# A change to a kernel

A Trainium2 kernel in raw Bass. Each change is traced through the code before it is run; then its result is given, and at the end why.

## The inputs

From the reference program:

~~~python
D_MODEL = 1024
BATCH = 1
SEQ = 512
DEPTH = 1
DEC_BATCH = 8
DEC_SEQ = 4
PAST_LEN = 4096
PAGE_SIZE = 128
HEAD_DIM = 64
Q_BLOCK = 128
NSA_HEADS = 8
NSA_KV_GROUPS = 2
NSA_HPG = NSA_HEADS // NSA_KV_GROUPS
CMP_LEN = 32
CMP_STRIDE = 16
CMP_HIDDEN = 2 * HEAD_DIM
SLC_LEN = 64
SLC_TOPN = 16
SLC_Q_BLOCK = 64
NSA_WIN = 512
FORCE_BONUS = 1.0e4
RWKV_HEADS = 8
RWKV_W = RWKV_HEADS * HEAD_DIM
R_DECAY = 64
R_ICLR = 64
R_GATE = 128
SHIFT_W = 3 * RWKV_W + R_DECAY + R_ICLR + R_GATE
GN_EPS = 64e-5
DIL_CONFIGS = ((128, 1), (512, 4), (2048, 16))
DIL_HPG = 4
DIL_HEADS = DIL_HPG * len(DIL_CONFIGS)
DIL_W = DIL_HEADS * HEAD_DIM
FF_HIDDEN = -(-8 * D_MODEL // (3 * 256)) * 256
NSA_Q = NSA_HEADS * HEAD_DIM
NSA_KV = 2 * NSA_KV_GROUPS * HEAD_DIM
NSA_GATE = 3 * NSA_HEADS
IN_SPLITS = (NSA_Q, NSA_KV, NSA_KV, NSA_KV, NSA_GATE, SHIFT_W, DIL_W, DIL_W, DIL_W, 3 * D_MODEL)
IN_W = sum(IN_SPLITS)
DEEPNORM_ALPHA = (2 * DEPTH) ** 0.25
DEEPNORM_BETA = (8 * DEPTH) ** -0.25
~~~

The reference program's inputs, by name, type and shape:

~~~text
x_prompt: float32 [1, 512, 1024]
x_sample: float32 [8, 4, 1024]
cache_nsa_cmp: float32 [1, 320, 2, 2, 128, 64]
cache_nsa_slc: float32 [1, 320, 2, 2, 128, 64]
cache_nsa_win: float32 [1, 8, 2, 2, 512, 64]
state_rwkv: float32 [1, 8, 8, 64, 64]
state_rwkv_shift: float32 [1, 8, 1, 1792]
cache_dil0: float32 [1, 8, 2, 4, 128, 64]
cache_dil1: float32 [1, 8, 2, 4, 512, 64]
cache_dil2: float32 [1, 8, 2, 4, 2048, 64]
page_table: int32 [8, 32]
c_prompt: float32 [1, 1024]
c_sample: float32 [8, 1024]
w_ada: float32 [1, 1024, 6144]
b_ada: float32 [1, 6144]
w_in: float32 [1, 1024, 8472]
phi_w1: float32 [1, 2, 32, 64, 128]
phi_pe: float32 [1, 2, 32, 64]
phi_w2: float32 [1, 2, 128, 64]
rw_mu: float32 [1, 1792]
rw_w0: float32 [1, 512]
rw_w2: float32 [1, 64, 512]
rw_a0: float32 [1, 512]
rw_a2: float32 [1, 64, 512]
rw_g2: float32 [1, 128, 512]
rw_kk: float32 [1, 512]
rw_ka: float32 [1, 512]
rw_rk: float32 [1, 8, 64]
rw_gn_g: float32 [1, 512]
rw_gn_b: float32 [1, 512]
w_br_a: float32 [1, 512, 1024]
w_br_b: float32 [1, 512, 1024]
w_br_c: float32 [1, 256, 1024]
w_o: float32 [1, 1024, 1024]
ln1_g: float32 [1, 1024]
ln1_b: float32 [1, 1024]
ln2_g: float32 [1, 1024]
ln2_b: float32 [1, 1024]
w_ffn1: float32 [1, 1024, 5632]
w_ffn2: float32 [1, 2816, 1024]
~~~

## The kernel

This version passes the check below. Parts that the changes do not touch are left out, as marked.

~~~python
import math
from contextlib import ExitStack
import numpy as np
import concourse.bass as bass
from concourse import mybir
P = 128
D = 1024
KD = D // P
SEQ = 512
DB, DT = 8, 4
NS = DB * DT
NT = SEQ + NS
HN = NT // 2
# ... lines 14 to 20 left out
FF = 2816
ALPHA = 2.0 ** 0.25
GN_EPS = 64e-5
LN_EPS = 1e-5
# ... lines 25 to 43 left out
TILES = {}
# ... lines 45 to 58 left out
PROW = {}
_r = 0
for _n, _c in PROWS:
    PROW[_n] = _r
# ... lines 63 to 66 left out
class Chain:
    def __init__(self, eng, sem):
        self.eng, self.sem, self.n = eng, sem, 0
    def __call__(self, ins):
        ins.then_inc(self.sem, 1)
        self.n += 1
        self.eng.wait_ge(self.sem, self.n)
# ... lines 74 to 83 left out
def sb_maker(nc, ctx, phase):
    return lambda name, shape, dt=F32: ctx.enter_context(nc.sbuf_tensor(f"{phase}_{name}", shape, dt))
def ps_maker(nc, ctx, phase):
    return lambda name, shape: ctx.enter_context(nc.psum_tensor(f"{phase}_{name}", shape, F32))
def conditioning(nc, a, m):
    with ExitStack() as ctx:
        sem, sb, ps = (f(nc, ctx, "ada") for f in (sem_maker, sb_maker, ps_maker))
        xtok = sb("xtok", [P, 5, D])
        hT = sb("hT", [P, KD, NT])
        xT = sb("xT", [P, KD, NT])
# ... lines 94 to 102 left out
        loaded = sem("loaded")
# ... lines 104 to 106 left out
        vch, modulated, high, saved = sem("vch"), sem("modulated"), sem("high"), sem("saved")
# ... lines 108 to 132 left out
            def _(act):
                act.wait_ge(loaded, NLOAD)
                nc.scalar.activation(c9[:, :], c9[:, :], ACT.Silu).then_inc(silu, 1)
                act.wait_ge(modulated, 1)
                for k in range(KD):
                    nc.scalar.activation(m["hh"][:, k], hT[:, k], ACT.Copy).then_inc(high, 1)
# ... lines 139 to 165 left out
                dve.tensor_copy(m["prm"][:, :], psc[:, 0:NPROW]).then_inc(cev, 1)
# ... lines 167 to 178 left out
                chain(dve.tensor_scalar(m["modT"][:, KD:2 * KD, :], m["modT"][:, KD:2 * KD, :], 1.0, None, ALU.add))
# ... lines 180 to 199 left out
        r = dve.tensor_tensor(m["modT"][:, t0 + 4 * j:t0 + 4 * j + 4, :],
                              turned.rearrange("p (i j c) -> p j i c", i=4, j=4)[:, j, :, 0:1 + DB],
                              m["prm"][:, PROW["b_ada"] + t0 + 4 * j:PROW["b_ada"] + t0 + 4 * j + 4]
                              .unsqueeze(2).to_broadcast([P, 4, 1 + DB]), ALU.add)
# ... lines 204 to 213 left out
def split_high(eng, hi, x):
    return eng.tensor_copy(hi, x)
def split_low(eng, lo, x, hi):
    return eng.tensor_tensor(lo, x, hi.bitcast(F32), ALU.subtract)
def split_product(pe, out, w, x, first, last):
    parts = ((w[0], x[0]), (w[0], x[1]), (w[1], x[0]))
    for n, (l, r) in enumerate(parts):
        for h in range(2):
            i = pe.matmul(out[:, h, 0:HN], l, r[:, h * HN:(h + 1) * HN], start=(first and n == 0), stop=(last and n == 2))
    return i
# ... lines 224 to 226 left out
        first = min(heads, key=lambda x: (x[0], x[1]))
# ... lines 228 to 240 left out
        sem, sb, ps = (f(nc, ctx, "inp") for f in (sem_maker, sb_maker, ps_maker))
# ... lines 242 to 244 left out
        of = lambda name: [n for n, x in enumerate(self.tiles) if 0 <= x[1] - TILE0[name] < TILES[name]]
        self.shift, self.gates = of("pb"), of("ga")
# ... lines 247 to 250 left out
        self.wh, self.wl = sb("wh", [P, 2, KD, P], F32R), sb("wl", [P, 2, KD, P], F32R)
# ... lines 252 to 255 left out
        self.acc = ps("acc", [P, 2, 512])
        self.tb = ps("tb", [P, 512])
        self.loaded = [sem(f"w{i}") for i in range(self.NW)]
        self.high, self.low, self.done, self.evac, self.turned, self.kept, self.sig = (
            sem(s) for s in ("high", "low", "done", "evac", "turned", "kept", "sig"))
        self.stored = [sem(f"st{i}") for i in range(3)]
# ... lines 262 to 264 left out
        self.ch = sem("ch")
    def at(self, n, k=0.0):
# ... lines 267 to 282 left out
        for n, (c, t, rows) in enumerate(self.tiles):
# ... lines 284 to 317 left out
        ident, acc, o = self.m["ident"], self.acc, self.o
# ... lines 319 to 335 left out
        for n, (c, t, rows) in enumerate(self.tiles):
# ... lines 337 to 390 left out
        for n, (c, t, rows) in enumerate(self.tiles):
# ... lines 392 to 406 left out
    def vector(self, dve):
        for n, (c, t, rows) in enumerate(self.tiles):
            yield self.at(n - 1, -0.4) if n else self.at(0) - 0.9
            dve.wait_ge(self.high, n + 1)
            split_low(dve, self.wl[:, n % 2, :, 0:rows], self.w[:, n % self.NW, :, 0:rows], self.wh[:, n % 2, :, 0:rows]).then_inc(self.low, 1)
# ... lines 412 to 418 left out
    for g, (win, _) in enumerate(DIL):
# ... lines 420 to 425 left out
        rows = TM[SEQ + b * DT:SEQ + (b + 1) * DT]
# ... lines 427 to 432 left out
        for g, (win, _) in enumerate(DIL):
# ... lines 434 to 442 left out
    for name, w, heads, rows, cut in (("dil2", 2048, 8, 1, 28), ("dil1", 512, 8, 4, 4), ("win", 512, 4, 4, 4), ("dil0", 128, 8, 16, 1)):
        src = a["cache_nsa_win" if name == "win" else f"cache_{name}"][0].rearrange("b v h t d -> (b v h) (t d)")
        dst = a[f"o_{name}_s"][0].rearrange("b v h t d -> (b v h) (t d)")
# ... lines 446 to 451 left out
    first, last = 15, len(proj.tiles) - 2
    for i, (dst, src) in enumerate(pieces):
# ... lines 454 to 457 left out
def head_sums(pe, out, ones, x, ready=None):
# ... lines 459 to 461 left out
def halves(ap):
    return ap.rearrange("p (h c) -> p h c", h=2)
# ... lines 464 to 472 left out
class Mixer:
    def __init__(self, nc, a, m, ctx, proj):
        sem, sb, ps = (f(nc, ctx, "rw") for f in (sem_maker, sb_maker, ps_maker))
# ... lines 476 to 478 left out
        self.omka, self.eps = sb("omka", [P, 4]), sb("eps", [P, 1])
# ... lines 480 to 482 left out
        self.ld, self.av, self.tmp, self.cum = (sb(n, [P, 4, P]) for n in ("ld", "av", "tmp", "cum"))
# ... lines 484 to 493 left out
        self.S = sb("S", [P, 4, HD])
        self.X1, self.U = sb("X1", [P, 512]), sb("U", [P, 512])
        self.sq = sb("sq", [P, 4, P])
        flat = lambda x: x.rearrange("p h c -> p (h c)")
# ... lines 498 to 502 left out
        self.B, self.C, self.D = ps("B", [P, 2, 512]), ps("C", [P, 2, 512]), ps("D", [P, 512])
        self.uses = 0
        self.pach, self.sach, self.nach = (sem(n) for n in ("pach", "sach", "nach"))
        self.consts, self.sht, self.ch, self.free = (sem(n) for n in ("consts", "sht", "ch", "free"))
        self.pbl, self.mixed, self.squashed, self.lora, self.lorad, self.squares, self.summed, self.rooted = (
            sem(n) for n in ("pbl", "mixed", "squashed", "lora", "lorad", "squares", "summed", "rooted"))
        self.bonused, self.bsum, self.cumd, self.exps, self.final, self.turned, self.tkept = (
            sem(n) for n in ("bonused", "bsum", "cumd", "exps", "final", "turned", "tkept"))
# ... lines 511 to 513 left out
        self.s0, self.x1, self.x1k, self.osp, self.ok, self.u, self.uk, self.sd, self.sk, self.od, self.oadd, self.cch = (
            sem(n) for n in ("s0", "x1", "x1k", "osp", "ok", "u", "uk", "sd", "sk", "od", "oadd", "cch"))
        self.mean, self.cen, self.var, self.std, self.gated, self.normed, self.nch, self.back, self.fin, self.fink = (
            sem(n) for n in ("mean", "cen", "var", "std", "gated", "normed", "nch", "back", "fin", "fink"))
    at = staticmethod(lambda h: (slice((h % 2) * 64, (h % 2) * 64 + 64), h // 2))
    pos = staticmethod(lambda h: (h % 2) * 4 + h // 2)
    def rows(self, name):
        return self.m["prm"][:, PROW[name]:PROW[name] + 4]
# ... lines 522 to 573 left out
        m, D, xm = self.m, self.D, self.xm
# ... lines 575 to 619 left out
        nc, D, m = self.nc, self.D, self.m
# ... lines 621 to 662 left out
        m, D, xm, pbt, tmp, kk, kp, bb = self.m, self.D, self.xm, self.pbt, self.tmp, self.kk, self.kp, self.bb
        prm = m["prm"]
# ... lines 665 to 737 left out
        pos, at = self.pos, self.at
# ... lines 739 to 800 left out
        split = lambda x: x.rearrange("p (a f) c -> p a f c", a=2)
# ... lines 802 to 837 left out
        pos, at, C, S = self.pos, self.at, self.C, self.S
# ... lines 839 to 907 left out
    def state_vector(self, dve):
        C, S = self.C, self.S
# ... lines 910 to 931 left out
        m, D, ones = self.m, self.D, self.m["headones"]
# ... lines 933 to 995 left out
    def __init__(self, nc, a, m, ot, sem, sb):
        self.a, self.out, self.ot = a, m["sample_state_out"], ot
        self.S = sb("sS", [P, self.HR, HD])
        self.tmp = sb("stmp", [P, self.HH, HD])[:, :, :]
        self.qs = sb("sq_", [P, DT, 6, HD])
        self.q = [self.qs[:, t] for t in range(DT)]
        self.vs = sb("vs", [P, DT, self.HR])
        self.sa = sb("sa", [P, self.HR])
        self.o = sb("o", [P, DT, self.HR])
        self.loaded, self.ch, self.done, self.back = (sem(s) for s in ("sloaded", "sch", "sdone", "sback"))
# ... lines 1006 to 1060 left out
        sem, sb = (f(nc, ctx, "rws") for f in (sem_maker, sb_maker))
# ... lines 1062 to 1066 left out
            def _(sp):
                weave(proj.sync(sp), mix.sync(sp))
                proj.finish(sp)
                sp.wait_ge(m["prompt_state_out"], 16)
            @block.tensor
            def _(pe):
                weave(proj.tensor(pe), mix.prepare_tensor(pe), mix.chunk_tensor(pe), mix.state_tensor(pe), mix.norm_tensor(pe))
            @block.scalar
            def _(act):
                weave(proj.scalar(act), mix.prepare_scalar(act), mix.chunk_scalar(act), mix.state_scalar(act), mix.norm_scalar(act))
            @block.vector
            def _(dve):
                weave(proj.vector(dve), mix.prepare_vector(dve), mix.chunk_vector(dve), mix.state_vector(dve), mix.norm_vector(dve),
                      mix.sample.vector(dve, PROLOGUE + 2, 10))
            @block.gpsimd
            def _(pool):
                weave(mix.pool(pool), shift_caches(pool, proj, a, m["copied"]))
class Compression:
# ... lines 1085 to 1087 left out
        sem, sb, ps = (f(nc, ctx, "cmp") for f in (sem_maker, sb_maker, ps_maker))
        self.nc, self.a, self.m = nc, a, m
        self.work = [(s, c) for s in range(DB - 1) for c in range(4)] + [(s, c) for c in range(4) for s in (DB, DB - 1)]
        self.steps = [w for w, (s, c) in enumerate(self.work) if s < DB]
        self.nhalf = lambda s: 2 if s < DB else 1
        self.rows = lambda s: P if s < DB else SEQ // 16
# ... lines 1094 to 1104 left out
        first = sb("R", [P, 4, 2, 1024])
# ... lines 1106 to 1114 left out
        self.pT = ps("pT", [P, 4, 512])
# ... lines 1116 to 1232 left out
    def scalar(self, act):
        nc = self.nc
        def high(w):
            if w >= 2:
                act.wait_ge(self.hd, w - 1)
            for k, at, x in self.keep_at(w):
                act.wait_ge(self.turned, k + 1)
                nc.scalar.activation(self.RTh[at], x, ACT.Copy).then_inc(self.high, 1)
# ... lines 1241 to 1243 left out
        for w in range(len(self.steps)):
# ... lines 1245 to 1254 left out
            nc.scalar.activation(self.hid[:, w % 2, 0:nw], self.pH[:, w % 2, 0:nw], ACT.Gelu_apprx_tanh,
                                 bias=self.hc[:, c // 2:c // 2 + 1]).then_inc(self.act, 1)
    def vector(self, dve):
        m, pt = self.m, self.pt
        ch = Chain(dve, self.ix)
# ... lines 1260 to 1280 left out
        def low(k, at, x):
            dve.wait_ge(self.high, k + 1)
            split_low(dve, self.RTl[at], x, self.RTh[at]).then_inc(self.kept, 1)
# ... lines 1284 to 1313 left out
class Dilated:
    NK = 129
    PIECE = 43
    NB = 3
    def __init__(self, nc, a, m, ctx, cmp):
# ... lines 1319 to 1341 left out
    def load(self, eng, i):
        g, v, p = self.order[i]
        a, done = self.a, self.here[i % self.NB]
# ... lines 1345 to 1349 left out
        for h in range(4):
            if g > 0 and p == 2:
                eng.dma_start(buf[NS * h:NS * (h + 1), self.NK - 1 - n0, :], a["TM"][SEQ:NT, c + h * HD:c + (h + 1) * HD]).then_inc(done, 16)
            for t in range(DT):
                dst = buf[NS * h + t:NS * (h + 1):DT]
# ... lines 1355 to 1363 left out
    def sync(self, sp):
# ... lines 1365 to 1379 left out
        last = len(self.order) - self.NB + 1
# ... lines 1381 to 1397 left out
    def tensor(self, pe):
        m, cmp = self.m, self.cmp
        yield -2
        pe.wait_ge(self.fl, 16)
        pe.wait_ge(cmp.pek, 1)
        for n in range(6):
            i = pe.transpose((cmp.pH if n < 4 else cmp.pK)[0:NS, 1, (n % 4) * P:(n % 4 + 1) * P], self.qf[:, n, :], m["ident"][:, :])
        i.then_inc(self.qtr, 1)
        pe.wait_ge(self.qk, 2)
        yield 50
        pe.wait_ge(self.fin, 1)
        pe.wait_ge(cmp.ok, len(cmp.steps))
        pe.transpose(cmp.pK[0:HD, 0, 0:P], self.oo[:, :], m["ident"][:, :]).then_inc(self.ft, 1)
    def scalar(self, act):
        nc, s, st = self.nc, self.s, self.st
        for g in range(3):
            yield self.at(self.order.index((g, 0, 2)), 1.7)
            act.wait_ge(self.sx, g + 1)
            nc.scalar.activation(s[:, g, :], s[:, g, :], ACT.Exp, bias=st[:, 0, g:g + 1], accum_out=st[:, 1, g:g + 1]).then_inc(self.ex, 1)
        yield self.at(len(self.order), -0.2)
        act.wait_ge(self.sx, 4)
        nc.scalar.activation(st[:, 3, :], st[:, 0, :], ACT.Exp, scale=-1.0, bias=self.tot[:, 0:1]).then_inc(self.ex, 1)
        yield 50
        qA = prompt_tiles(self.m)["qA"]
        act.wait_ge(self.m["queries_in"], 32)
        nc.scalar.activation(qA, qA, ACT.Copy, scale=HD ** -0.5).then_inc(self.m["queries_scaled"], 1)
    def vector(self, dve):
# ... lines 1425 to 1432 left out
        for i, (g, v, p) in enumerate(self.order):
# ... lines 1434 to 1439 left out
            if v == 0:
# ... lines 1441 to 1443 left out
                dve.sem_inc(self.used, 1)
# ... lines 1445 to 1448 left out
            else:
# ... lines 1450 to 1453 left out
                dve.sem_inc(self.used, 1)
# ... lines 1455 to 1481 left out
def compress_and_dilate(nc, a, m):
    with ExitStack() as ctx:
        cmp = Compression(nc, a, m, ctx)
        dil = Dilated(nc, a, m, ctx, cmp)
        with nc.Block() as block:
            @block.sync
            def _(sp):
                cmp.sync(sp)
                dil.sync(sp)
            @block.gpsimd
            def _(pool):
                cmp.pool(pool)
            @block.tensor
            def _(pe):
                weave(cmp.tensor(pe), dil.tensor(pe))
            @block.scalar
            def _(act):
                weave(cmp.scalar(act), dil.scalar(act))
# ... lines 1500 to 1587 stand in the diff
    with ExitStack() as ctx:
        sem, sb, ps = (f(nc, ctx, "mrg") for f in (sem_maker, sb_maker, ps_maker))
        w = sb("w", [P, 3, NB, P])
        wh, wl = sb("wh", [P, 2, NB, P], F32R), sb("wl", [P, 2, NB, P], F32R)
        xh, xl = sb("xh", [P, NB, NT], F32R), sb("xl", [P, NB, NT], F32R)
        mh, ml = sb("mh", [P, KD, NT], F32R), sb("ml", [P, KD, NT], F32R)
        gt = sb("gt", [P, 6, NT])
        t1 = sb("t1", [P, NT])
        t2 = sb("t2", [P, NT])
        acc = ps("acc", [P, 4, 2, 512])
        xloaded, xhigh, xlow, whigh, wlow, sig, done, used, ch, out, oused, merged = (
# ... lines 1599 to 1604 stand in the diff
        with nc.Block() as block:
            @block.sync
            def _(sp):
                def load(i):
# ... lines 1609 to 1611 left out
                    if i >= KD:
                        sp.dma_start(w[:, i % 3, 0:KD, :], a["w_o"][0].rearrange("(k p) n -> p k n", p=P)[:, :, n * P:(n + 1) * P]).then_inc(loaded[i % 3], 16)
                        return
                    at = 0
                    for name, _, nk in BR:
                        sp.dma_start(w[:, i % 3, at:at + nk, :],
                                     a[name][0].rearrange("(k p) n -> p k n", p=P)[:, :, n * P:(n + 1) * P]).then_inc(loaded[i % 3], 16)
                        at += nk
                def gates(n):
                    if n >= 2:
                        sp.wait_ge(used, 3 * (n - 1))
# ... lines 1623 to 1625 left out
                for n in range(KD):
                    load(n)
                    gates(n)
                    if n == 2:
                        for k in range(KD):
# ... lines 1631 to 1636 stand in the diff
                    act.wait_ge(loaded[i % 3], arrived(i))
                    if i >= 2:
                        act.wait_ge(done if i < KD + 2 else out, 3 * (i - 1) if i < KD + 2 else i - KD - 1)
                    nc.scalar.activation(wh[:, i % 2, 0:chunks(i)], w[:, i % 3, 0:chunks(i)], ACT.Copy).then_inc(whigh, 1)
                at = 0
                for _, src, nk in BR:
                    nc.scalar.activation(xh[:, at:at + nk, :], m[src][:, :, :], ACT.Copy).then_inc(xhigh, 1)
                    at += nk
                    if at == 4:
                        weights(0)
                for n in range(KD):
                    act.wait_ge(gl[n % 2], 48 * (n // 2 + 1))
                    nc.scalar.activation(gt[:, 3 * (n % 2):3 * (n % 2) + 3, :], gt[:, 3 * (n % 2):3 * (n % 2) + 3, :], ACT.Sigmoid).then_inc(sig, 1)
# ... lines 1650 to 1655 stand in the diff
                    at = 0
                    pe.wait_ge(wlow, n + 1)
                    for b, (_, src, nk) in enumerate(BR):
                        u = 3 * n + b
                        if n == 0:
                            pe.wait_ge(xlow, b + 1)
                        if u >= 4:
                            pe.wait_ge(used, u - 3)
                        for k in range(nk):
                            i = split_product(pe, acc[:, u % 4], (wh[:, n % 2, at + k], wl[:, n % 2, at + k]),
                                              (xh[:, at + k], xl[:, at + k]), k == 0, k == nk - 1)
                        i.then_inc(done, 1)
                        at += nk
                for n in range(KD):
                    pe.wait_ge(wlow, KD + n + 1)
                    pe.wait_ge(used, 3 * KD)
                    if n >= 4:
                        pe.wait_ge(oused, n - 3)
                    for k in range(KD):
                        if n == 0:
# ... lines 1676 to 1681 stand in the diff
                def weights(i):
                    dve.wait_ge(whigh, i + 1)
                    split_low(dve, wl[:, i % 2, 0:chunks(i)], w[:, i % 3, 0:chunks(i)], wh[:, i % 2, 0:chunks(i)]).then_inc(wlow, 1)
                at = 0
                for b, (_, src, nk) in enumerate(BR):
                    dve.wait_ge(xhigh, b + 1)
                    split_low(dve, xl[:, at:at + nk, :], m[src][:, :, :], xh[:, at:at + nk, :]).then_inc(xlow, 1)
                    at += nk
                    if b == 0:
                        weights(0)
                for n in range(KD):
# ... lines 1693 to 1697 left out
                    dve.wait_ge(done, u + 1)
                    c(dve.tensor_tensor(halves(t1[:, :]), ac(u), g(0), ALU.mult))
                    dve.sem_inc(used, 1)
                    dve.wait_ge(done, u + 2)
                    c(dve.tensor_tensor(halves(t2[:, :]), ac(u + 1), g(1), ALU.mult))
                    dve.sem_inc(used, 1)
                    c(dve.tensor_tensor(t1[:, :], t1[:, :], t2[:, :], ALU.add))
                    dve.wait_ge(done, u + 3)
                    c(dve.tensor_tensor(halves(t2[:, :]), ac(u + 2), g(2), ALU.mult))
                    dve.sem_inc(used, 1)
                    c(dve.tensor_tensor(t1[:, :], t1[:, :], t2[:, :], ALU.add))
# ... lines 1709 to 1722 stand in the diff
    PIECES += [(n, 2, k0, min(KD, NF - k0)) for n in range(KD) for k0 in range(0, NF, KD)]
    PER_N = -(-NF // KD)
    N1 = 2 * NF
# ... lines 1726 to 1752 stand in the diff
                    elif i == N1:
                        pe.wait_ge(used, NF)
                    elif k0 == 0 and t >= 4:
# ... lines 1756 to 1816 stand in the diff
    units = [(qt, "A", h) for qt in range(4) for h in range(8)] + [(qt, "C", h) for qt in range(4) for h in range(4)]
    NU = len(units)
    mod_at = [4 + l for l in range(KD)] + [17 + l for l in range(KD)]
    turn_at = [mod_at[KD - 1] + 3, mod_at[2 * KD - 1] + 3]
    outs = [(31, 0, 4), (33, 4, 4), (35, 8, 4), (38, 12, 4), (46, 16, 4), (53, 20, 4)]
    with ExitStack() as ctx:
        sem, sb, ps = (f(nc, ctx, "pat") for f in (sem_maker, sb_maker, ps_maker))
# ... lines 1824 to 1828 left out
        pT = sb("pT", [P, 2, 3, SEQ])
# ... lines 1830 to 1838 left out
        qs, sc, sr, sx, sxt, ex, ee, tr, tk, pv, oe, ch = (
            sem(n) for n in ("qs", "sc", "sr", "sx", "sxt", "ex", "ee", "tr", "tk", "pv", "oe", "ch"))
        wl = [sem(f"wl{i}") for i in range(4)]
# ... lines 1842 to 1862 left out
        with nc.Block() as block:
            @block.sync
            def _(sp):
                for buf, name in ((qC, "qc"), (kC, "kc")):
                    t = TILE0[name] * P
                    sp.dma_start(buf[:, :, :], a["PT"][t:t + 768, 0:SEQ].rearrange("(n p) t -> p n t", p=P)).then_inc(loadedC, 16)
                c = TM_COL["vc"]
                sp.dma_start(vC[:, :, :], a["TM"][0:SEQ, c:c + 768].rearrange("(k p) c -> p k c", p=P)).then_inc(loadedC, 16)
                for l in range(2 * KD):
                    if l >= 4:
                        sp.wait_ge(mstep, l - 3)
                    t = (2 + 2 * (l // KD)) * KD * P
                    sp.dma_start(wada[:, l % 4, :], a["w_ada"][0, l % KD * P:(l % KD + 1) * P, t:t + ADA_W]).then_inc(wl[l % 4], 16)
                new_cache_rows(sp, a, m["token_rows_out"])
            @block.tensor
            def _(pe):
# ... lines 1879 to 1903 left out
                def out(n):
                    _, first, count = outs[n]
# ... lines 1906 to 1943 left out
            def _(act):
                for i in range(NU + 6):
# ... lines 1946 to 1974 left out
                    if i < NU:
# ... lines 1976 to 1980 left out
                        if units[i][1] == "C":
                            act.wait_ge(sxt, others(i) + 1)
                            nc.scalar.activation(st[:, i % 6, 3, 0:3], st[:, i % 6, 0, 0:3], ACT.Exp, scale=-1.0,
                                                 bias=tot[:, i % 6, 0:1]).then_inc(ee, 1)
            @block.vector
            def _(dve):
# ... lines 1987 to 2003 left out
                def weights(u):
                    qt, kind, h = units[u]
                    dve.wait_ge(ex, 3 * u + 3)
                    den, w, e = (st[:, u % 6, j, 0:3] for j in (1, 2, 3))
                    if kind == "A":
                        g = m["gateP"][:, qt, 3 * h:3 * h + 3]
                        c(dve.tensor_scalar(den, den, 1e-30, None, ALU.max))
                        c(dve.reciprocal(den, den))
                        c(dve.tensor_tensor(w, den, g, ALU.mult))
                    else:
                        dve.wait_ge(ee, others(u) + 1)
                        c(dve.tensor_tensor(den, den, e, ALU.mult))
                        c(dve.tensor_reduce(tot[:, u % 6, 1:2], den, AX, ALU.add))
                        c(dve.reciprocal(tot[:, u % 6, 1:2], tot[:, u % 6, 1:2]))
                        c(dve.tensor_scalar(w, e, tot[:, u % 6, 1:2], None, ALU.mult))
# ... lines 2019 to 2049 left out
def sample_nsa(nc, a, m):
# ... lines 2051 to 2053 left out
    with ExitStack() as ctx:
        sem, sb, ps = (f(nc, ctx, "sna") for f in (sem_maker, sb_maker, ps_maker))
# ... lines 2056 to 2123 left out
        with nc.Block() as block:
# ... lines 2125 to 2210 left out
            def _(pe):
# ... lines 2212 to 2313 left out
                def selected():
                    banks = (pA, pB)
# ... lines 2316 to 2419 left out
            def _(dve):
                c = Chain(dve, ch)
                def first():
# ... lines 2423 to 2539 left out
                def last():
# ... lines 2541 to 2553 left out
def build(nc, a):
    with ExitStack() as ctx:
        def sb(name, shape, dt=F32):
            return ctx.enter_context(nc.sbuf_tensor(name, shape, dt))
# ... lines 2558 to 2563 left out
        for name in ("copied", "shift_rows_out", "token_rows_out", "sample_state_out", "prompt_state_out", "y_out0", "y_out1",
                     "queries_in", "queries_scaled", "keys_in"):
            m[name] = ctx.enter_context(nc.semaphore(name))
        with ExitStack() as mixer:
            m["obT"] = mixer.enter_context(nc.sbuf_tensor("obT", [P, 4, NT], F32))
# ... lines 2569 to 2573 left out
            for name, chunks in (("oaT", 4), ("ocT", 2)):
                m[name] = mixer.enter_context(nc.sbuf_tensor(name, [P, chunks, NT], F32))
            with ExitStack() as nsa:
                m["kcvc"] = nsa.enter_context(nc.sbuf_tensor("kcvc", [P, 2 * (DB + 1) * 256], F32))
                m["kcT"] = m["kcvc"][:, 0:(DB + 1) * 256].rearrange("p (s w) -> p s w", s=DB + 1)
                m["vc"] = m["kcvc"][:, (DB + 1) * 256:].rearrange("p (s h c) -> p s h c", s=DB + 1, h=2)
                m["idx"] = nsa.enter_context(nc.sbuf_tensor("idx", [P, 4, 2 * DB], I32))
                with ExitStack() as prompt:
                    m["shared"] = prompt.enter_context(nc.sbuf_tensor("shared", [P, Dilated.NB * Dilated.PIECE * HD], F32))
                    compress_and_dilate(nc, a, m)
# ... lines 2584 to 2589 stand in the diff
def finish(nc, a, m):
    with nc.Block() as block:
        @block.sync
        def _(sp):
            sp.wait_ge(m["copied"], 16 * len(cache_pieces(a)))
            sp.wait_ge(m["token_rows_out"], 16 * NEW_ROW_STORES)
FIRST = [conditioning, project_and_mix]
def constants():
# ... lines 2598 to 2650 left out
def kernel(**inputs):
# ... lines 2652 to 2661 left out
    for i, (shape, name) in enumerate(_OUTS):
        args["o_" + name] = nc.dram_tensor(f"out_{i}_dram", shape, F32, kind="ExternalOutput").ap()
# ... lines 2664 to 2668 left out
~~~

## The check

Each version is built for the chip and then run in the instruction-level simulator with its race detector on. The run must end, and the outputs must be finite and agree with the reference within bounds. A version can fail by a data race, a semaphore race, a deadlock, NaN or inf, wrong values, a read of memory that it has not written, or a refusal by the build. The simulator fills memory that was never written with NaN and refuses most reads of bytes that still belong to an earlier tile.

## Change 1, to the kernel above

~~~diff
--- before.py
+++ after.py
@@ -1500,88 +1500,56 @@
             @block.vector
             def _(dve):
                 weave(cmp.vector(dve), dil.vector(dve))
-def layer_norm_t(nc, a, m, tag, xin, out_tokens=None, gain="ln1"):
-    prm = m["prm"]
-    with ExitStack() as ctx:
-        sem, sb, ps = (f(nc, ctx, tag) for f in (sem_maker, sb_maker, ps_maker))
-        ones = sb("ones", [P, P])
-        eps = sb("eps", [P, 1])
-        mu = sb("mu", [P, NT])
-        sq = sb("sq", [P, 2, NT])
-        acc = ps("acc", [P, 2, 2, 512])
-        y = sb("y", [P, 2, 512])
-        pT = ps("pT", [P, 2, 512])
-        ch, o1, summed, cen, var, std, ready, turned, kept = (sem(s) for s in (
-            "ch", "o1", "summed", "cen", "var", "std", "ready", "turned", "kept"))
-        stored = [m["y_out0"], m["y_out1"]]
-        work = [(t, h) for t in range(5) for h in range(2)] if out_tokens else []
-        rows = lambda t: P if t < 4 else NS
-        with nc.Block() as block:
-            @block.tensor
-            def _(pe):
-                pe.wait_ge(o1, 1)
-                for k in range(KD):
-                    for h in range(2):
-                        i = pe.matmul(acc[:, 0, h, 0:HN], ones[:, :], xin[:, k, h * HN:(h + 1) * HN], start=(k == 0), stop=(k == KD - 1))
-                i.then_inc(summed, 1)
-                for k in range(KD):
-                    pe.wait_ge(cen, k + 1)
-                    for h in range(2):
-                        i = pe.matmul(acc[:, 1, h, 0:HN], ones[:, :], sq[:, k % 2, h * HN:(h + 1) * HN], start=(k == 0), stop=(k == KD - 1))
-                    i.then_inc(var, 1)
-                for w, (t, h) in enumerate(work):
-                    if w == 0:
-                        pe.wait_ge(ready, KD)
-                    if w >= 2:
-                        pe.wait_ge(kept, w - 1)
-                    for j in range(4):
-                        i = pe.transpose(pT[0:rows(t), w % 2, j * P:(j + 1) * P], xin[:, 4 * h + j, t * P:t * P + rows(t)], m["ident"][:, :])
-                    i.then_inc(turned, 1)
-            @block.scalar
-            def _(act):
-                act.wait_ge(var, KD)
-                nc.scalar.activation(halves(sq[:, 0]), acc[:, 1, :, 0:HN], ACT.Sqrt, bias=eps[:, :], scale=1.0 / D).then_inc(std, 1)
-                if work:
-                    for w, (t, h) in enumerate(work):
-                        act.wait_ge(kept, w + 1)
-                        if t < 4:
-                            dst = a[out_tokens[0]][0, t * P:(t + 1) * P, h * 512:(h + 1) * 512]
-                        else:
-                            dst = a[out_tokens[1]].rearrange("b t d -> (b t) d")[:, h * 512:(h + 1) * 512]
-                        act.dma_start(dst, y[0:rows(t), w % 2, :]).then_inc(stored[w % 2], 16)
-                    for s in range(2):
-                        act.wait_ge(stored[s], 16 * (len(work) // 2))
-            @block.vector
-            def _(dve):
-                c = Chain(dve, ch)
-                c(dve.memset(eps[:, :], LN_EPS))
-                dve.memset(ones[:, :], 1.0).then_inc(o1, 1)
-                dve.wait_ge(summed, 1)
-                c(dve.tensor_scalar(halves(mu[:, :]), acc[:, 0, :, 0:HN], -1.0 / D, None, ALU.mult))
-                for k in range(KD):
-                    c(dve.tensor_tensor(xin[:, k], xin[:, k], mu[:, :], ALU.add))
-                    if k >= 2:
-                        dve.wait_ge(var, k - 1)
-                    dve.tensor_tensor(sq[:, k % 2], xin[:, k], xin[:, k], ALU.mult).then_inc(cen, 1)
-                dve.wait_ge(std, 1)
-                c(dve.reciprocal(mu[:, :], sq[:, 0]))
-                for k in range(KD):
-                    c(dve.tensor_tensor(xin[:, k], xin[:, k], mu[:, :], ALU.mult))
-                    g, b = PROW[gain + "_g"] + k, PROW[gain + "_b"] + k
-                    dve.tensor_scalar(xin[:, k], xin[:, k], prm[:, g:g + 1], prm[:, b:b + 1], ALU.mult, ALU.add).then_inc(ready, 1)
-                for w, (t, h) in enumerate(work):
-                    dve.wait_ge(turned, w + 1)
-                    if w >= 2:
-                        dve.wait_ge(stored[w % 2], 16 * (w // 2))
-                    dve.tensor_copy(y[0:rows(t), w % 2, :], pT[0:rows(t), w % 2, :]).then_inc(kept, 1)
+class Norm:
+    def __init__(self, m, sem, acc):
+        self.m, self.acc = m, acc
+        self.sq, self.ones, self.eps = m["oaT"][:, 0:3], m["oaT"][:, 3, 0:P], m["oaT"][:, 3, P:P + 1]
+        self.rstd, self.mu = m["obT"][:, 1], m["obT"][:, 2]
+        self.const, self.summed, self.centred, self.squared, self.var, self.std = (
+            sem(s) for s in ("nconst", "nsum", "ncen", "nsq", "nvar", "nstd"))
+    def constants(self, dve, c):
+        c(dve.memset(self.eps, LN_EPS))
+        c(dve.memset(self.ones, 1.0))
+        dve.sem_inc(self.const, 1)
+    def of(self, slot, x, k, pe, first, last):
+        for h in range(2):
+            i = pe.matmul(self.acc[:, slot, h, 0:HN], self.ones, x[:, h * HN:(h + 1) * HN], start=first, stop=last)
+        return i
+    def tensor(self, pe, residual):
+        pe.wait_ge(self.const, 1)
+        for k in range(KD):
+            pe.wait_ge(residual, max(5, k + 1))
+            i = self.of(0, self.m["xT"][:, k], k, pe, k == 0, k == KD - 1)
+        i.then_inc(self.summed, 1)
+        for k in range(KD):
+            pe.wait_ge(self.squared, k + 1)
+            self.of(1, self.sq[:, k % 3], k, pe, k == 0, k == KD - 1).then_inc(self.var, 1)
+    def warm(self, nc, act):
+        act.wait_ge(self.const, 1)
+        nc.scalar.activation(self.mu[:, 0:1], self.eps, ACT.Sqrt)
+    def scalar(self, nc, act):
+        for k in range(KD):
+            act.wait_ge(self.centred, k + 1)
+            if k >= 3:
+                act.wait_ge(self.var, k - 2)
+            nc.scalar.activation(self.sq[:, k % 3], self.m["xT"][:, k], ACT.Square).then_inc(self.squared, 1)
+        act.wait_ge(self.var, KD)
+        nc.scalar.activation(halves(self.rstd), self.acc[:, 1, :, 0:HN], ACT.Sqrt, bias=self.eps, scale=1.0 / D).then_inc(self.std, 1)
+    def vector(self, dve, c):
+        dve.wait_ge(self.summed, 1)
+        c(dve.tensor_scalar(halves(self.mu), self.acc[:, 0, :, 0:HN], -1.0 / D, None, ALU.mult))
+        for k in range(KD):
+            dve.tensor_tensor(self.m["xT"][:, k], self.m["xT"][:, k], self.mu, ALU.add).then_inc(self.centred, 1)
+        dve.wait_ge(self.std, 1)
+        c(dve.reciprocal(self.rstd, self.rstd))
 def gated_residual(dve, c, x, n, acc, modT, gate, tmp):
     g = gate + n
-    flat = tmp
-    c(dve.tensor_copy(halves(flat), acc))
-    c(dve.tensor_scalar(flat[:, 0:SEQ], flat[:, 0:SEQ], modT[:, g, 0:1], None, ALU.mult))
-    s = flat[:, SEQ:NT].rearrange("p (b t) -> p b t", t=DT)
-    c(dve.tensor_tensor(s, s, modT[:, g, 1:9].unsqueeze(2).to_broadcast([P, DB, DT]), ALU.mult))
-    c(dve.scalar_tensor_tensor(x[:, n], x[:, n], ALPHA, flat, ALU.mult, ALU.add))
+    dve.tensor_scalar(tmp[:, 0:HN], acc[:, 0], modT[:, g, 0:1], None, ALU.mult).then_inc(c.sem, 1)
+    dve.tensor_scalar(tmp[:, HN:SEQ], acc[:, 1, 0:SEQ - HN], modT[:, g, 0:1], None, ALU.mult).then_inc(c.sem, 1)
+    c.n += 2
+    c(dve.tensor_tensor(tmp[:, SEQ:NT].rearrange("p (b t) -> p b t", t=DT), acc[:, 1, SEQ - HN:HN].rearrange("p (b t) -> p b t", t=DT),
+                        modT[:, g, 1:9].unsqueeze(2).to_broadcast([P, DB, DT]), ALU.mult))
+    c(dve.scalar_tensor_tensor(x[:, n], x[:, n], ALPHA, tmp, ALU.mult, ALU.add))
 def merge(nc, a, m):
     BR = (("w_br_a", "oaT", 4), ("w_br_b", "obT", 4), ("w_br_c", "ocT", 2))
     NB = 10
@@ -1599,6 +1567,10 @@
             sem(s) for s in ("xl", "xhigh", "xlow", "whigh", "wlow", "sig", "done", "used", "ch", "out", "oused", "merged"))
         gl = [sem(f"g{i}") for i in range(2)]
         loaded = [sem(f"w{i}") for i in range(3)]
+        fload = [sem(f"f{i}") for i in range(3)]
+        fhigh = sem("fhigh")
+        norm = Norm(m, sem, acc)
+        w1r = a["w_ffn1"][0].rearrange("(k p) n -> p k n", p=P)
         def arrived(i):
             return 16 * sum(3 if j < KD else 1 for j in range(i % 3, i + 1, 3))
         chunks = lambda i: NB if i < KD else KD
@@ -1631,6 +1603,10 @@
                             sp.dma_start(m["xT"][:, k, :], saved_rows(a, k)).then_inc(xloaded, 16)
                 for n in range(KD):
                     load(KD + n)
+                    if n == 2:
+                        for j in range(3):
+                            at = (j % 2) * FF + j // 2 * P
+                            sp.dma_start(m["fw"][:, j], w1r[:, :, at:at + P]).then_inc(fload[j], 16)
             @block.scalar
             def _(act):
                 def weights(i):
@@ -1650,6 +1626,12 @@
                     weights(n + 1)
                 for i in range(KD + 1, 2 * KD):
                     weights(i)
+                    if KD + 3 <= i < KD + 6:
+                        j = i - KD - 3
+                        act.wait_ge(fload[j], 16)
+                        nc.scalar.activation(m["fwh"][:, j], m["fw"][:, j], ACT.Copy).then_inc(fhigh, 1)
+                norm.warm(nc, act)
+                norm.scalar(nc, act)
             @block.tensor
             def _(pe):
                 for n in range(KD):
@@ -1676,6 +1658,7 @@
                             pe.wait_ge(merged, k + 1)
                         i = split_product(pe, acc[:, n % 4], (wh[:, n % 2, k], wl[:, n % 2, k]), (mh[:, k], ml[:, k]), k == 0, k == KD - 1)
                     i.then_inc(out, 1)
+                norm.tensor(pe, oused)
             @block.vector
             def _(dve):
                 c = Chain(dve, ch)
@@ -1709,14 +1692,18 @@
                     c(split_high(dve, mh[:, n], t1[:, :]))
                     c(split_low(dve, ml[:, n], t1[:, :], mh[:, n]))
                     dve.sem_inc(merged, 1)
+                norm.constants(dve, c)
                 dve.wait_ge(xloaded, 16 * KD)
                 for n in range(KD):
                     if n + 1 < KD:
                         weights(KD + n + 1)
+                    if 4 <= n < 7:
+                        dve.wait_ge(fhigh, n - 3)
+                        c(split_low(dve, m["fwl"][:, n - 4], m["fw"][:, n - 4], m["fwh"][:, n - 4]))
                     dve.wait_ge(out, n + 1)
                     gated_residual(dve, c, m["xT"], n, acc[:, n % 4, :, 0:HN], m["modT"], 2 * KD, t1[:, :])
                     dve.sem_inc(oused, 1)
-    layer_norm_t(nc, a, m, "ln1", m["xT"])
+                norm.vector(dve, c)
 def feed_forward(nc, a, m):
     NF = FF // P
     PIECES = [(t, u, 0, KD) for t in range(NF) for u in range(2)]
@@ -1726,27 +1713,58 @@
     with ExitStack() as ctx:
         sem, sb, ps = (f(nc, ctx, "ffn") for f in (sem_maker, sb_maker, ps_maker))
         fh, fl = sb("fh", [P, NF, NT], F32R), sb("fl", [P, NF, NT], F32R)
-        w = sb("w", [P, 3, KD, P])
-        wh, wl = sb("wh", [P, 3, KD, P], F32R), sb("wl", [P, 3, KD, P], F32R)
+        w, wh, wl = m["fw"], m["fwh"], m["fwl"]
         sil, tmp = m["ocT"], m["obT"][:, 0]
         acc = ps("acc", [P, 4, 2, 512])
         hh, hl = sb("hh", [P, KD, NT], F32R), sb("hl", [P, KD, NT], F32R)
         loaded = [sem(f"w{i}") for i in range(3)]
-        hsplit, wsplit, done, sd, used, used2, ch = (sem(s) for s in ("hsplit", "wsplit", "done", "sd", "used", "used2", "ch"))
+        hsplit, whigh, wsplit, done, sd, used, used2, ch = (sem(s) for s in ("hsplit", "whigh", "wsplit", "done", "sd", "used", "used2", "ch"))
+        scaled, gained, shifted, finished, hhigh = (sem(s) for s in ("scaled", "gained", "shifted", "finished", "hhigh"))
+        scaled2, gained2, turned = (sem(s) for s in ("scaled2", "gained2", "turned"))
+        kept = [sem("kept0"), sem("kept1")]
+        stored = [m["y_out0"], m["y_out1"]]
+        norm = Norm(m, sem, acc)
+        prm = m["prm"]
+        tmps = (m["obT"][:, 0], m["obT"][:, 3], m["ocT"][:, 0])
+        rows = lambda t: P if t < 4 else NS
+        work = [(t, h) for h in range(2) for t in range(5)]
+        ys = [w[:, :, :, :].rearrange("p i k n -> p (i k n)")[:, 512 * i:512 * i + 512] for i in range(6)]
+        ys += [m["oaT"][:, :, :].rearrange("p k t -> p (k t)")[:, 512 * i:512 * i + 512] for i in range(4)]
+        banks = acc[:, :, :, :].rearrange("p s h x -> p (s h) x")
+        gain = lambda tag, k: (prm[:, PROW[tag + "_g"] + k:PROW[tag + "_g"] + k + 1], prm[:, PROW[tag + "_b"] + k:PROW[tag + "_b"] + k + 1])
         w1r = a["w_ffn1"][0].rearrange("(k p) n -> p k n", p=P)
         w2r = a["w_ffn2"][0].rearrange("(k p) n -> p k n", p=P)
         with nc.Block() as block:
             @block.sync
             def _(sp):
                 for i, (t, u, k0, nk) in enumerate(PIECES):
-                    if i >= 3:
-                        sp.wait_ge(wsplit, i - 2)
+                    if i < 3:
+                        continue
+                    if i >= 6:
+                        sp.wait_ge(wsplit, i - 5)
                     src = w2r[:, k0:k0 + nk, t * P:(t + 1) * P] if u == 2 else w1r[:, :, u * FF + t * P:u * FF + (t + 1) * P]
                     sp.dma_start(w[:, i % 3, 0:nk, :], src).then_inc(loaded[i % 3], 16)
+                for j, (t, h) in enumerate(work):
+                    sp.wait_ge(kept[j % 2], j // 2 + 1)
+                    if t < 4:
+                        dst = a["o_y_p"][0, t * P:(t + 1) * P, h * 512:(h + 1) * 512]
+                    else:
+                        dst = a["o_y_s"].rearrange("b t d -> (b t) d")[:, h * 512:(h + 1) * 512]
+                    sp.dma_start(dst, ys[j][0:rows(t), :]).then_inc(stored[j % 2], 16)
+                for s in range(2):
+                    sp.wait_ge(stored[s], 16 * (len(work) // 2))
             @block.tensor
             def _(pe):
+                for k in range(KD):
+                    pe.wait_ge(hsplit, k + 1)
+                    for i in range(3):
+                        n = split_product(pe, acc[:, i], (wh[:, i, k], wl[:, i, k]), (hh[:, k], hl[:, k]), k == 0, k == KD - 1)
+                        if k == KD - 1:
+                            n.then_inc(done, 1)
                 for i, (t, u, k0, nk) in enumerate(PIECES):
-                    pe.wait_ge(wsplit, i + 1)
+                    if i < 3:
+                        continue
+                    pe.wait_ge(wsplit, i - 2)
                     if i < N1:
                         if i >= 4:
                             pe.wait_ge(used, (i - 4) // 2 + 1)
@@ -1756,61 +1774,122 @@
                         pe.wait_ge(used2, t - 3)
                     slot = t % 4 if u == 2 else i % 4
                     for k in range(nk):
-                        if i == 0:
-                            pe.wait_ge(hsplit, k + 1)
                         x = (fh[:, k0 + k], fl[:, k0 + k]) if u == 2 else (hh[:, k], hl[:, k])
                         n = split_product(pe, acc[:, slot], (wh[:, i % 3, k], wl[:, i % 3, k]), x,
                                           k0 + k == 0, k0 + k == (NF if u == 2 else KD) - 1)
                     n.then_inc(done, 1)
+                norm.tensor(pe, used2)
+                pe.wait_ge(norm.std, 1)
+                for j, (t, h) in enumerate(work):
+                    if j % 5 == 0:
+                        pe.wait_ge(gained2, 4 * (h + 1))
+                    if j >= 8:
+                        pe.wait_ge(kept[j % 2], (j - 8) // 2 + 1)
+                    for x in range(4):
+                        i = pe.transpose(banks[0:rows(t), j % 8, x * P:(x + 1) * P], m["xT"][:, 4 * h + x, t * P:t * P + rows(t)], m["ident"][:, :])
+                    i.then_inc(turned, 1)
             @block.scalar
             def _(act):
+                def shift(k):
+                    g, b = gain("ln1", k)
+                    act.wait_ge(scaled, k + 1)
+                    nc.scalar.activation(m["xT"][:, k], m["xT"][:, k], ACT.Identity, bias=b, scale=g).then_inc(gained, 1)
+                    act.wait_ge(gained, k + 1)
+                    if k >= 3:
+                        act.wait_ge(hsplit, k - 2)
+                    nc.scalar.activation(tmps[k % 3][:, 0:SEQ], m["xT"][:, k, 0:SEQ], ACT.Identity,
+                                         bias=m["modT"][:, 3 * KD + k, 0:1], scale=m["modT"][:, 4 * KD + k, 0:1]).then_inc(shifted, 1)
+                def high(k):
+                    act.wait_ge(shifted, k + 1)
+                    act.wait_ge(finished, k + 1)
+                    nc.scalar.activation(hh[:, k], tmps[k % 3], ACT.Copy).then_inc(hhigh, 1)
+                def weights(i):
+                    nk = PIECES[i][3]
+                    act.wait_ge(loaded[i % 3], 16 * (i // 3))
+                    act.wait_ge(done, i - 2)
+                    nc.scalar.activation(wh[:, i % 3, 0:nk], w[:, i % 3, 0:nk], ACT.Copy).then_inc(whigh, 1)
+                shift(0)
+                for k in range(KD):
+                    if k + 1 < KD:
+                        shift(k + 1)
+                    high(k)
+                weights(3)
                 for t in range(NF):
+                    for i in (2 * t + 4, 2 * t + 5):
+                        weights(i)
                     act.wait_ge(done, 2 * t + 1)
                     if t >= 2:
                         act.wait_ge(used, t - 1)
                     nc.scalar.activation(halves(sil[:, t % 2]), acc[:, 2 * t % 4, :, 0:HN], ACT.Silu).then_inc(sd, 1)
+                for i in range(N1 + 2, len(PIECES)):
+                    weights(i)
+                norm.warm(nc, act)
+                norm.scalar(nc, act)
+                for k in range(KD):
+                    g, b = gain("ln2", k)
+                    act.wait_ge(scaled2, k + 1)
+                    nc.scalar.activation(m["xT"][:, k], m["xT"][:, k], ACT.Identity, bias=b, scale=g).then_inc(gained2, 1)
+                for j, (t, h) in enumerate(work):
+                    if j % 2:
+                        act.wait_ge(turned, j + 1)
+                        nc.scalar.activation(ys[j][0:rows(t), :], banks[0:rows(t), j % 8, :], ACT.Copy).then_inc(kept[1], 1)
             @block.vector
             def _(dve):
                 c = Chain(dve, ch)
+                by_seq = lambda x: x[:, SEQ:NT].rearrange("p (b t) -> p b t", t=DT)
+                of_seq = lambda t: m["modT"][:, t, 1:9].unsqueeze(2).to_broadcast([P, DB, DT])
+                def scale(k):
+                    dve.tensor_tensor(m["xT"][:, k], m["xT"][:, k], norm.rstd, ALU.mult).then_inc(scaled, 1)
+                def sampled(k):
+                    t = tmps[k % 3]
+                    dve.wait_ge(gained, k + 1)
+                    c(dve.tensor_tensor(by_seq(t), by_seq(m["xT"][:, k]), of_seq(4 * KD + k), ALU.mult))
+                    c(dve.tensor_tensor(by_seq(t), by_seq(t), of_seq(3 * KD + k), ALU.add))
+                    dve.sem_inc(finished, 1)
+                def low(k):
+                    dve.wait_ge(hhigh, k + 1)
+                    split_low(dve, hl[:, k], tmps[k % 3], hh[:, k]).then_inc(hsplit, 1)
+                scale(0)
+                scale(1)
                 for k in range(KD):
-                    scale, shift = 4 * KD + k, 3 * KD + k
-                    c(dve.tensor_scalar(tmp[:, 0:SEQ], m["xT"][:, k, 0:SEQ], m["modT"][:, scale, 0:1], m["modT"][:, shift, 0:1],
-                                        ALU.mult, ALU.add))
-                    by_seq = lambda x: x[:, SEQ:NT].rearrange("p (b t) -> p b t", t=DT)
-                    of_seq = lambda t: m["modT"][:, t, 1:9].unsqueeze(2).to_broadcast([P, DB, DT])
-                    c(dve.tensor_tensor(by_seq(tmp), by_seq(m["xT"][:, k]), of_seq(scale), ALU.mult))
-                    c(dve.tensor_tensor(by_seq(tmp), by_seq(tmp), of_seq(shift), ALU.add))
-                    c(split_high(dve, hh[:, k], tmp[:, :]))
-                    c(split_low(dve, hl[:, k], tmp[:, :], hh[:, k]))
-                    dve.sem_inc(hsplit, 1)
+                    if k >= 3:
+                        dve.wait_ge(hsplit, k - 2)
+                    sampled(k)
+                    if k:
+                        low(k - 1)
+                    if k + 2 < KD:
+                        scale(k + 2)
+                low(KD - 1)
                 def split(i):
                     nk = PIECES[i][3]
-                    dve.wait_ge(loaded[i % 3], 16 * (i // 3 + 1))
-                    if i >= 3:
-                        dve.wait_ge(done, i - 2)
-                    c(split_high(dve, wh[:, i % 3, 0:nk], w[:, i % 3, 0:nk]))
+                    dve.wait_ge(whigh, i - 2)
                     split_low(dve, wl[:, i % 3, 0:nk], w[:, i % 3, 0:nk], wh[:, i % 3, 0:nk]).then_inc(wsplit, 1)
-                split(0)
-                split(1)
+                split(3)
                 for t in range(NF):
-                    if t + 1 < NF:
-                        split(2 * t + 2)
-                        split(2 * t + 3)
+                    for i in (2 * t + 4, 2 * t + 5):
+                        split(i)
                     dve.wait_ge(sd, t + 1)
                     dve.wait_ge(done, 2 * t + 2)
                     c(dve.tensor_tensor(halves(tmp[:, :]), acc[:, (2 * t + 1) % 4, :, 0:HN], halves(sil[:, t % 2]), ALU.mult))
                     c(split_high(dve, fh[:, t], tmp[:, :]))
                     c(split_low(dve, fl[:, t], tmp[:, :], fh[:, t]))
                     dve.sem_inc(used, 1)
-                for n in range(-1, KD):
-                    for i in range(N1 + PER_N * (n + 1), min(len(PIECES), N1 + PER_N * (n + 2))):
-                        split(i)
-                    if n < 0:
-                        continue
+                norm.constants(dve, c)
+                at = N1 + 2
+                for n in range(KD):
+                    while at < min(len(PIECES), N1 + PER_N * (n + 1) + 3):
+                        split(at)
+                        at += 1
                     dve.wait_ge(done, N1 + PER_N * (n + 1))
                     gated_residual(dve, c, m["xT"], n, acc[:, n % 4, :, 0:HN], m["modT"], 5 * KD, tmp[:, :])
                     dve.sem_inc(used2, 1)
-    layer_norm_t(nc, a, m, "ln2", m["xT"], out_tokens=("o_y_p", "o_y_s"), gain="ln2")
+                norm.vector(dve, c)
+                for k in range(KD):
+                    dve.tensor_tensor(m["xT"][:, k], m["xT"][:, k], norm.rstd, ALU.mult).then_inc(scaled2, 1)
+                for j, (t, h) in enumerate(work):
+                    if j % 2 == 0:
+                        dve.wait_ge(turned, j + 1)
+                        dve.tensor_copy(ys[j][0:rows(t), :], banks[0:rows(t), j % 8, :]).then_inc(kept[0], 1)
 def prompt_attention(nc, a, m):
     SA = slopes(GRP * HPG)
     SC = slopes(12)
@@ -2584,6 +2663,9 @@
                     prompt_attention(nc, a, m)
                 sample_nsa(nc, a, m)
             m["xT"] = mixer.enter_context(nc.sbuf_tensor("xT", [P, KD, NT], F32))
+            m["fw"] = mixer.enter_context(nc.sbuf_tensor("fw", [P, 3, KD, P], F32))
+            for name in ("fwh", "fwl"):
+                m[name] = mixer.enter_context(nc.sbuf_tensor(name, [P, 3, KD, P], F32R))
             merge(nc, a, m)
             feed_forward(nc, a, m)
         finish(nc, a, m)
~~~

### Trace

1. Hunks in order.
 - `layer_norm_t` is removed and `Norm` added. It takes scratch from `oaT` (`sq` = chunks 0..2, `ones`, `eps`) and `obT` (`rstd` = 1, `mu` = 2), PSUM `acc` slots 0 and 1, and six semaphores.
 - `gated_residual` reads PSUM directly in three pieces.
 - `merge`: semaphores `f0..f2` and `fhigh`; loads of `m["fw"]`; `fwh` on ACT, `fwl` on DVE; norm at the end of the PE, ACT and DVE streams.
 - `feed_forward`: pieces 0..2 come preloaded; new `whigh`; ACT makes the high parts of the weights and `hh`; modulation is split between ACT and DVE; the norm runs in the same block; output transposes run over eight banks; stores go from `sp`.
 - `build`: `fw`, `fwh`, `fwl`, each [P,3,8,128] of 4 bytes.

2. Space. The three new buffers take 3 x 12288 = 36864 bytes per partition.
 - `merge` holds 15360 + 20480 + 43520 + 34816 + 13056 + 4352 = 131584. Adding `obT`, `oaT`, `ocT`, `xT` (39168) and 36864 gives 207616 bytes.
 - The old `feed_forward` had 95744 + 34816 + 36864 + 39168 = 206592 and fitted. Growth over that peak is 1024 bytes. Against about 212800 usable, about 5200 remain for `modT`, `prm`, `ident` and others, whose full list is left out. The total cannot be finished, so a small risk remains.

3. `gated_residual`. HN = 272 and SEQ - HN = 240. The pieces cover tmp 0:272, 272:512 and 512:544, matching half 0, half 1 0:240 and half 1 240:272. The first two increment `c.sem`, `c.n += 2`, and the chained third waits for all three. Each instruction has one PSUM tensor input, as the Trainium skill's PSUM page requires. Closed.

4. Norm slots in `merge`. Does PE overwrite slot 0 early? Its last user is n=4, and `pe.wait_ge(residual, max(5, k + 1))` covers its evacuation. Slot 1 (n=5) is written after `squared` 1, which follows `centred`, `summed` and residual 8. `sq` slot k%3 is rewritten only after `var` k-2. Closed.

5. `warm`: `nc.scalar.activation(self.mu[:, 0:1], self.eps, ACT.Sqrt)` increments nothing. DVE later writes all of `mu` after `summed`. Is there a path from warm to that write? `summed` comes from PE, which waits on `const` and `oused`; neither follows warm. ACT's next increment is `squared`, after DVE's write. These two writes are therefore not ordered by semaphores. In time warm is eligible once `out` reaches 6 and ACT's last weight cast is finished, while the `mu` write needs all eight `out` products and sums. It is a possible B, in both norms.

6. Preloaded weights in `merge`. ACT casts j=0,1,2 after weights(11), (12), (13). DVE at n=4 first waits `whigh` 14, then `fhigh` 1; n=6 waits `fhigh` 3. weights(13) needs `out` 4, and that product needs `wlow` 12 from DVE n=2. No cycle. `fload[j]` reaches 16 from one DMA each. Closed.

7. `feed_forward` prologue. `shift(k)` waits `scaled` k+1, then its own `gained`, and reuses `tmps[k%3]` after `hsplit` k-2. `sampled(k)` writes columns 512:544 and ACT writes 0:512. `high(k)` waits both `shifted` and `finished`; `low(k)` waits `hhigh`. For k=3, ACT waits `hsplit` 1; DVE reaches low(0) in trip 1, which needs only high(0), so nothing circles. Closed.

8. Main loop counts. PE finishes pieces 0..2 with `done` = 3. Piece i then waits `wsplit` i-2, and for 4 <= i < 44 `used` (i-4)//2+1. ACT's `weights(i)` waits `loaded[i%3]` at 16*(i//3) and `done` i-2.
 - i=3: loaded[0] 16, done 1. Correct, since sync starts at i=3.
 - t=0: weights(4), weights(5) need done 2 and 3. Then Silu, `sd` 1, and DVE gives `used` 1.
 - t=1: weights(6) needs done 4 (piece 3); weights(7) needs done 5, piece 4, which needs `used` 1. Available.
 - t=10: weights(24) needs done 22: piece 21 needs used 9. weights(25) needs done 23: piece 22 needs used 10, given by t=9. Available.

9. Last trips. NF = 2816/128 = 22, so N1 = 44 and t ends at 21.
 - t=20: weights(44), (45) need done 42 and 43; piece 42 needs used 20, given by t=19. Fine.
 - t=21: `for i in (2 * t + 4, 2 * t + 5)` gives 46 and 47. weights(46) needs done 44: piece 43 needs used 20. Fine.
 - weights(47) runs `act.wait_ge(done, i - 2)` = 45, so piece 44 must have finished. PE at piece 44 takes `elif i == N1:` with `pe.wait_ge(used, NF)`, which is used 22.
 - `used` 22 comes from DVE's trip t=21, after `dve.wait_ge(sd, t + 1)` = sd 22. ACT issues that Silu only after weights(47) in the same trip.

10. Can any stream break this? DVE at t=21 first runs split(47), waiting `whigh` 45, also owed by weights(47). DVE thus holds at used 21, PE waits used 22, and ACT waits done 45. ACT's wait blocks its following instructions. The loop is closed and independent of timing. The old code had `if t + 1 < NF:` around the early splits; the new loops carry no such guard.

11. A second sign: both tails start at 46 (`range(N1 + 2, len(PIECES))` and `at = N1 + 2`), although trip 21 already took 46 and 47. The intended last early piece is 45. Those tails are never reached.

12. Output part, briefly. `ys[0..5]` fill 3072 floats of `fw`, and `ys[6..9]` use 2048 of `oaT`'s 2176. PE reuses banks 0 and 1 for j=8,9 after `kept[j%2]` reaches 1. Consistent, though unreachable.

13. Weighing. The unordered `mu` write in `warm` stands earlier in the program, but is a possible fault with widely separated accesses. The space margin is unproved. The cycle at t=21 among ACT (`done` 45), PE (`used` 22) and DVE (`whigh` 45) is met on every schedule, so the forecast is a hang in `feed_forward`.

Verdict before the run: it deadlocks (chance of passing: 3 in 100).

### Result

The version failed with a data race.

~~~text
RaceCondition: Single-core race (core 0)
WRITE(obT) without proper synchronization with prior op WRITE(obT) which is Activation instruction #1028, but this WRITE is only synchronized with Activation instructions through #1027.
Prior Instruction I-19011 : ACT Activation wait:S[mrg_nconst]>=1 out=[dt.float32@obT_set+1088:[[2176, 128], [1, 1]]] in=[dt.float32@oaT_set+1760:[[2176, 128], [1, 1]], 0, 1, 0] func=ActivationFunctionType.Sqrt 
Current Instruction I-20305 : DVE TensorScalarPtr wait:S[mrg_nsum]>=1 out=[dt.float32@obT_set+1088:[[2176, 128], [1, 544]]] in=[dt.float32@mrg_acc_set:[[4096, 128], [512, 2], [1, 272]], -0.0009765625] op0=AluOpType.mult reverse0=False op1=AluOpType.bypass reverse1=False apply_transpose=False is_tensor_scalar_addr=False is_scalar_tensor_tensor=False is_tensor_tensor_scan=False negate_second_output=False  update:S[mrg_ch]++1
~~~

## Trying a fix

Step 5 found it: ACT #1028 is `warm` writing `mu[:, 0:1]` (`obT` offset 1088), and DVE's I-20305 waits only `mrg_nsum`. The shared method gets a semaphore, which mends both norms. Steps 9 to 11's separate cycle on piece 47 is mended too.

~~~diff
--- before.py
+++ after.py
@@ -1506,6 +1506,6 @@
         self.sq, self.ones, self.eps = m["oaT"][:, 0:3], m["oaT"][:, 3, 0:P], m["oaT"][:, 3, P:P + 1]
         self.rstd, self.mu = m["obT"][:, 1], m["obT"][:, 2]
-        self.const, self.summed, self.centred, self.squared, self.var, self.std = (
-            sem(s) for s in ("nconst", "nsum", "ncen", "nsq", "nvar", "nstd"))
+        self.const, self.summed, self.centred, self.squared, self.var, self.std, self.warmed = (
+            sem(s) for s in ("nconst", "nsum", "ncen", "nsq", "nvar", "nstd", "nwarm"))
     def constants(self, dve, c):
         c(dve.memset(self.eps, LN_EPS))
@@ -1527,5 +1527,5 @@
     def warm(self, nc, act):
         act.wait_ge(self.const, 1)
-        nc.scalar.activation(self.mu[:, 0:1], self.eps, ACT.Sqrt)
+        nc.scalar.activation(self.mu[:, 0:1], self.eps, ACT.Sqrt).then_inc(self.warmed, 1)
     def scalar(self, nc, act):
         for k in range(KD):
@@ -1538,4 +1538,5 @@
     def vector(self, dve, c):
         dve.wait_ge(self.summed, 1)
+        dve.wait_ge(self.warmed, 1)
         c(dve.tensor_scalar(halves(self.mu), self.acc[:, 0, :, 0:HN], -1.0 / D, None, ALU.mult))
         for k in range(KD):
@@ -1816,5 +1817,5 @@
                 weights(3)
                 for t in range(NF):
-                    for i in (2 * t + 4, 2 * t + 5):
+                    for i in (2 * t + 4, 2 * t + 5) if t + 1 < NF else ():
                         weights(i)
                     act.wait_ge(done, 2 * t + 1)
@@ -1867,5 +1868,5 @@
                 split(3)
                 for t in range(NF):
-                    for i in (2 * t + 4, 2 * t + 5):
+                    for i in (2 * t + 4, 2 * t + 5) if t + 1 < NF else ():
                         split(i)
                     dve.wait_ge(sd, t + 1)
~~~

`warmed` orders ACT's write before DVE's write of `mu`; `warm` waits only `const`, which DVE gives earlier, so no cycle arises. In `feed_forward` the early pieces end at 45, both tails start at 46, and `used` 22 comes before ACT waits `done` 45. One more semaphore per norm is needed. Left-out lines and the not yet simulated second phase carry the remaining risk of another race. Chance of passing: 84 in 100.

The patched version passed the check.

The run confirms that no race is reported with `warmed` in place and that both blocks finish; the patched version was not run on a chip. It cures the fault by ordering the two writes. DVE now waits for the warm-up before writing `mu`, and pieces 46 and 47 are prepared only after trip 21, so the early preparation of piece 46 is given up; that of piece 47 could never finish. What stands before ACT's wait for `done` 45 is the Silu that gives `sd` 22; `used` 22 itself may arrive while ACT already waits. No run tested the two loop guards alone.

## Why change 1 failed

The rule that decides the case is the one the message applies: a write needs a synchronisation path from an earlier access to the same bytes on another engine. Elapsed time is no such path. In the removed `layer_norm_t` ACT had no warm-up write. Its Sqrt went to `sq[:, 0]` with an increment of `std`, for which DVE waited before `reciprocal`.

The second fault falls under another rule: an engine must not wait on a count whose supply depends on an instruction behind that wait in its own stream. Before the change `if t + 1 < NF:` kept the early splits out of the last trip.

On a chip, the Trainium skill's architecture page calls unsynchronised access to the same memory a real hazard: a late warm write would spoil column 0 of `mu`. The warm activation is normally eligible well before, so actual harm is unclear (not run).

The trace in hindsight. Step 5 found the exact pair. Step 13 went wrong, calling it "a possible fault with widely separated accesses" and ranking the later hang above it. It assumed that time separation makes such a race uncertain, though the stated check includes a race detector. Step 5's own finding that no semaphore path exists, together with `merge(nc, a, m)` standing before `feed_forward(nc, a, m)`, showed that the race is met first.

The second fault, steps 9 and 10, holds on recount, but no run showed it: the race ended the first run, and the patched version removes the cycle along with the race.

Step 11 rightly saw 46 and 47 taken twice. Its reading that 45 was the intended last early piece fits tails that start at 46, and the patched version passes with that split. The printed code does not settle the intent.

The space risk left open in step 2 did not come about: the patch adds no buffer, and the patched version passed.

To carry over. When an activation with no increment is added only to warm a table, check that the next read or write of its scratch output by another engine lies behind a count that the activation, a later compute instruction or an explicit drain of its engine gives, or behind a barrier that drains its engine. A missing path between engines, in a block that runs earlier, outranks a later deadlock under a race detector.
